# Per-head 64-row matmuls in the RWKV chunk recurrence and in the sample-state products

A Trainium2 kernel in raw Bass, reviewed for correctness before it was run.

## The reference

~~~python
import math
import jax, jax.numpy as jnp
from jax import lax
import numpy as np
D_MODEL = 1024
BATCH = 1
SEQ = 512
DEPTH = 2
DEC_BATCH = 8
DEC_SEQ = 4
PAST_LEN = 1024
PAGE_SIZE = 128
N_BRANCH = 4
D_BR = D_MODEL // N_BRANCH
HEAD_DIM = 64
N_HEADS = D_BR // HEAD_DIM
CONV_W = 3
POOL_WINDOWS = (2, 4, 8, 16)
POOL_GROUP = D_BR // len(POOL_WINDOWS)
POOL_CTX = max(POOL_WINDOWS) - 1
RANK_W = D_MODEL // 16
RANK_A = D_MODEL // 16
RANK_G = D_MODEL // 8
D_CONV_IN = 3 * D_BR
D_RWKV_IN = 3 * D_BR + RANK_W + RANK_A + RANK_G
D_POOL_IN = D_BR
D_SB_IN = 3 * D_BR
D_IN = D_CONV_IN + D_RWKV_IN + D_POOL_IN + D_SB_IN
IN_SPLITS = (D_CONV_IN, D_CONV_IN + D_RWKV_IN, D_CONV_IN + D_RWKV_IN + D_POOL_IN)
RWKV_SPLITS = (D_BR, 2 * D_BR, 3 * D_BR, 3 * D_BR + RANK_W, 3 * D_BR + RANK_W + RANK_A)
D_FF = ((8 * D_MODEL // 3 + 127) // 128) * 128
N_MOD = 9
SB_BLOCK = 128
SB_BIAS_INIT = -8.0
EPS = 1e-6
LNX_EPS = 64e-5
kernel_name = 'hybrid_conv_rwkv7_pool_stickbreak_step'
def rmsnorm(x, g):
    xf = x.astype(jnp.float32)
    y = xf * lax.rsqrt(jnp.mean(xf * xf, axis=-1, keepdims=True) + EPS)
    return (y * g.astype(jnp.float32)).astype(x.dtype)
def heads(t):
    return t.reshape(t.shape[:-1] + (N_HEADS, HEAD_DIM)).astype(jnp.float32)
def swiglu(u, w_up, w_down):
    h = u @ w_up
    a, b = jnp.split(h, 2, axis=-1)
    return (jax.nn.silu(a) * b) @ w_down
def short_conv_mixer(p, conv_prev, conv_w):
    b_gate, c_gate, xv = jnp.split(p, 3, axis=-1)
    z = c_gate * xv
    z_ext = jnp.concatenate([conv_prev.astype(z.dtype), z], axis=1)
    T = z.shape[1]
    y = conv_w[0] * z_ext[:, 0:T]
    for i in range(1, CONV_W):
        y = y + conv_w[i] * z_ext[:, i:i + T]
    return b_gate * y, z_ext[:, -(CONV_W - 1):]
def rwkv7_mixer(p, shift_prev, wkv_prev, mu, w0, w_w2, a0, w_a2, w_g2, k_k, k_a, r_k, lnx_g, lnx_b):
    B, T, _ = p.shape
    p_prev = jnp.concatenate([shift_prev[:, None, :].astype(p.dtype), p[:, :-1]], axis=1)
    xs = p + (p_prev - p) * mu
    r, k, v, wd, ad, gd = jnp.split(xs, RWKV_SPLITS, axis=-1)
    w_log = -jax.nn.softplus(-(w0 + jnp.tanh(wd) @ w_w2)) - 0.5
    decay = jnp.exp(-jnp.exp(w_log.astype(jnp.float32)))
    a = jax.nn.sigmoid(a0 + ad @ w_a2)
    g = jax.nn.sigmoid(gd) @ w_g2
    kk = heads(k * k_k)
    kk = kk / jnp.maximum(jnp.sqrt(jnp.sum(kk * kk, axis=-1, keepdims=True)), 1e-12)
    k = k * (1.0 + (a - 1.0) * k_a)
    r_h, w_h, k_h, v_h, a_h = heads(r), heads(decay), heads(k), heads(v), heads(a)
    def step(S, inp):
        r_t, w_t, k_t, v_t, kk_t, a_t = inp
        sa = jnp.einsum('bhij,bhj->bhi', S, -kk_t)
        S = (S * w_t[:, :, None, :] + sa[..., None] * (kk_t * a_t)[:, :, None, :]
             + v_t[..., None] * k_t[:, :, None, :])
        return S, jnp.einsum('bhij,bhj->bhi', S, r_t)
    seq = tuple(jnp.moveaxis(t, 1, 0) for t in (r_h, w_h, k_h, v_h, kk, a_h))
    S_last, y = lax.scan(step, wkv_prev.astype(jnp.float32), seq)
    y = jnp.moveaxis(y, 0, 1)
    mean = jnp.mean(y, axis=-1, keepdims=True)
    var = jnp.mean(jnp.square(y - mean), axis=-1, keepdims=True)
    y = (y - mean) * lax.rsqrt(var + LNX_EPS) * heads(lnx_g) + heads(lnx_b)
    bonus = jnp.sum(r_h * k_h * heads(r_k), axis=-1, keepdims=True) * v_h
    out = (y + bonus).reshape(B, T, D_BR).astype(p.dtype) * g
    return out, p[:, -1], S_last
def pool_mixer(p, pool_prev, pos0, w_pool, pool_scale):
    B, T, _ = p.shape
    z_ext = jnp.concatenate([pool_prev.astype(p.dtype), p], axis=1).astype(jnp.float32)
    cs = jnp.concatenate([jnp.zeros((B, 1, D_BR), jnp.float32), jnp.cumsum(z_ext, axis=1)], axis=1)
    pos = pos0 + jnp.arange(T)
    outs = []
    for gi, w in enumerate(POOL_WINDOWS):
        sl = slice(gi * POOL_GROUP, (gi + 1) * POOL_GROUP)
        s = cs[:, POOL_CTX + 1:POOL_CTX + 1 + T, sl] - cs[:, POOL_CTX + 1 - w:POOL_CTX + 1 - w + T, sl]
        cnt = jnp.minimum(w, pos + 1).astype(jnp.float32)[None, :, None]
        outs.append(s / cnt - z_ext[:, POOL_CTX:, sl])
    d = jnp.stack(outs, axis=2).astype(p.dtype)
    y = jnp.einsum('btgc,gcd->btgd', d, w_pool).reshape(B, T, D_BR) * pool_scale
    return y, z_ext[:, -POOL_CTX:].astype(p.dtype)
def stick_breaking(q, k, v, qpos, kpos, sb_bias):
    z = jnp.einsum('bqhd,bkhd->bhqk', q.astype(jnp.float32), k.astype(jnp.float32)) * (HEAD_DIM ** -0.5)
    z = z + sb_bias.astype(jnp.float32)[None, :, None, None]
    causal = kpos[None, :] < qpos[:, None]
    log_keep = jnp.where(causal, jax.nn.log_sigmoid(-z), 0.0)
    after = lax.cumsum(log_keep, axis=3, reverse=True) - log_keep
    A = jnp.where(causal, jnp.exp(jax.nn.log_sigmoid(z) + after), 0.0)
    return jnp.einsum('bhqk,bkhd->bqhd', A, v.astype(jnp.float32)).astype(v.dtype)
def sb_attention(q, k_all, v_all, pos0, sb_bias):
    B, T, H, d = q.shape
    kpos = jnp.arange(k_all.shape[1])
    qpos = pos0 + jnp.arange(T)
    blk = SB_BLOCK if T % SB_BLOCK == 0 else T
    nb = T // blk
    qb = jnp.moveaxis(q.reshape(B, nb, blk, H, d), 1, 0)
    pb = qpos.reshape(nb, blk)
    o = lax.map(lambda args: stick_breaking(args[0], k_all, v_all, args[1], kpos, sb_bias), (qb, pb))
    return jnp.moveaxis(o, 0, 1).reshape(B, T, H * d)
def trunk_layer(l, x, c, pos0, k_past, v_past, conv_prev, shift_prev, wkv_prev, pool_prev, P):
    B, T, D = x.shape
    mod = (jax.nn.silu(c) @ P['ada_w'][l] + P['ada_b'][l]).reshape(B, N_MOD, D)
    sh1, sc1, g1, sh2, sc2, g2, sh3, sc3, g3 = [mod[:, i][:, None, :] for i in range(N_MOD)]
    ng = P['norm_g'][l]
    u = rmsnorm(x, ng[0]) * (1.0 + sc1) + sh1
    x = x + 0.5 * g1 * swiglu(u, P['w_ffn_up'][l, 0], P['w_ffn_down'][l, 0])
    u = rmsnorm(x, ng[1]) * (1.0 + sc2) + sh2
    proj = u @ P['w_in'][l]
    p_conv, p_rwkv, p_pool, p_sb = jnp.split(proj, IN_SPLITS, axis=-1)
    y_a, conv_new = short_conv_mixer(p_conv, conv_prev, P['conv_w'][l])
    y_b, shift_new, wkv_new = rwkv7_mixer(
        p_rwkv, shift_prev, wkv_prev, P['rwkv_mu'][l], P['rwkv_w0'][l], P['rwkv_w2'][l],
        P['rwkv_a0'][l], P['rwkv_a2'][l], P['rwkv_g2'][l], P['rwkv_k_k'][l], P['rwkv_k_a'][l],
        P['rwkv_r_k'][l], P['rwkv_lnx_g'][l], P['rwkv_lnx_b'][l])
    y_c, pool_new = pool_mixer(p_pool, pool_prev, pos0, P['pool_w'][l], P['pool_scale'][l])
    q, k, v = jnp.split(p_sb, 3, axis=-1)
    q = rmsnorm(q.reshape(B, T, N_HEADS, HEAD_DIM), P['q_norm_g'][l])
    k = rmsnorm(k.reshape(B, T, N_HEADS, HEAD_DIM), P['k_norm_g'][l])
    v = v.reshape(B, T, N_HEADS, HEAD_DIM)
    k_all = jnp.concatenate([k_past.astype(k.dtype), k], axis=1)
    v_all = jnp.concatenate([v_past.astype(v.dtype), v], axis=1)
    y_d = sb_attention(q, k_all, v_all, pos0, P['sb_bias'][l])
    merged = jnp.zeros_like(x)
    for i, y_i in enumerate((y_a, y_b, y_c, y_d)):
        merged = merged + jax.nn.sigmoid(u @ P['w_gate'][l, i]) * (y_i @ P['w_branch'][l, i])
    x = x + g2 * (merged @ P['w_out'][l])
    u = rmsnorm(x, ng[2]) * (1.0 + sc3) + sh3
    x = x + 0.5 * g3 * swiglu(u, P['w_ffn_up'][l, 1], P['w_ffn_down'][l, 1])
    return x, (k, v, conv_new, shift_new, wkv_new, pool_new)
def setup_inputs(seed: int = 0) -> dict:
    key = jax.random.key(seed)
    keys = list(jax.random.split(key, 48))
    f32 = jnp.float32
    L = DEPTH
    def nrm(shape, scale):
        return jax.random.normal(keys.pop(), shape, f32) * scale
    def near(shape, base):
        return base + nrm(shape, 0.02)
    n_pages = PAST_LEN // PAGE_SIZE
    n_used = DEC_BATCH * n_pages
    n_phys = (n_used * 5 + 3) // 4
    page_table = jax.random.permutation(keys.pop(), n_phys)[:n_used].reshape(DEC_BATCH, n_pages).astype(jnp.int32)
    return {
        'x_prompt': nrm((BATCH, SEQ, D_MODEL), 1.0),
        'x_sample': nrm((DEC_BATCH, DEC_SEQ, D_MODEL), 1.0),
        'c_prompt': nrm((BATCH, D_MODEL), 1.0),
        'c_sample': nrm((DEC_BATCH, D_MODEL), 1.0),
        'cache_k': nrm((L, n_phys, PAGE_SIZE, N_HEADS, HEAD_DIM), 1.0),
        'cache_v': nrm((L, n_phys, PAGE_SIZE, N_HEADS, HEAD_DIM), 1.0),
        'page_table': page_table,
        'state_conv': nrm((L, DEC_BATCH, CONV_W - 1, D_BR), 0.5),
        'state_shift': nrm((L, DEC_BATCH, D_RWKV_IN), 0.5),
        'state_wkv': nrm((L, DEC_BATCH, N_HEADS, HEAD_DIM, HEAD_DIM), 0.5),
        'state_pool': nrm((L, DEC_BATCH, POOL_CTX, D_BR), 0.5),
        'ada_w': nrm((L, D_MODEL, N_MOD * D_MODEL), 0.5 * D_MODEL ** -0.5),
        'ada_b': nrm((L, N_MOD * D_MODEL), 0.02),
        'norm_g': near((L, 3, D_MODEL), 1.0),
        'w_ffn_up': nrm((L, 2, D_MODEL, 2 * D_FF), D_MODEL ** -0.5),
        'w_ffn_down': nrm((L, 2, D_FF, D_MODEL), D_FF ** -0.5),
        'w_in': nrm((L, D_MODEL, D_IN), D_MODEL ** -0.5),
        'conv_w': nrm((L, CONV_W, D_BR), CONV_W ** -0.5),
        'rwkv_mu': jax.random.uniform(keys.pop(), (L, D_RWKV_IN), f32),
        'rwkv_w0': nrm((L, D_BR), 1.0),
        'rwkv_w2': nrm((L, RANK_W, D_BR), 0.1 * RANK_W ** -0.5),
        'rwkv_a0': nrm((L, D_BR), 0.1),
        'rwkv_a2': nrm((L, RANK_A, D_BR), RANK_A ** -0.5),
        'rwkv_g2': nrm((L, RANK_G, D_BR), RANK_G ** -0.5),
        'rwkv_k_k': near((L, D_BR), 0.85),
        'rwkv_k_a': near((L, D_BR), 1.0),
        'rwkv_r_k': nrm((L, D_BR), 0.1),
        'rwkv_lnx_g': near((L, D_BR), 1.0),
        'rwkv_lnx_b': nrm((L, D_BR), 0.02),
        'pool_w': nrm((L, len(POOL_WINDOWS), POOL_GROUP, POOL_GROUP), POOL_GROUP ** -0.5),
        'pool_scale': near((L, D_BR), 1.0),
        'q_norm_g': near((L, HEAD_DIM), 1.0),
        'k_norm_g': near((L, HEAD_DIM), 1.0),
        'sb_bias': SB_BIAS_INIT + nrm((L, N_HEADS), 0.5),
        'w_gate': nrm((L, N_BRANCH, D_MODEL, D_MODEL), D_MODEL ** -0.5),
        'w_branch': nrm((L, N_BRANCH, D_BR, D_MODEL), D_BR ** -0.5),
        'w_out': nrm((L, D_MODEL, D_MODEL), D_MODEL ** -0.5),
    }
def reference(x_prompt, x_sample, c_prompt, c_sample, cache_k, cache_v, page_table,
              state_conv, state_shift, state_wkv, state_pool,
              ada_w, ada_b, norm_g, w_ffn_up, w_ffn_down, w_in, conv_w,
              rwkv_mu, rwkv_w0, rwkv_w2, rwkv_a0, rwkv_a2, rwkv_g2, rwkv_k_k, rwkv_k_a, rwkv_r_k,
              rwkv_lnx_g, rwkv_lnx_b, pool_w, pool_scale, q_norm_g, k_norm_g, sb_bias,
              w_gate, w_branch, w_out):
    P = {'ada_w': ada_w, 'ada_b': ada_b, 'norm_g': norm_g, 'w_ffn_up': w_ffn_up,
         'w_ffn_down': w_ffn_down, 'w_in': w_in, 'conv_w': conv_w, 'rwkv_mu': rwkv_mu,
         'rwkv_w0': rwkv_w0, 'rwkv_w2': rwkv_w2, 'rwkv_a0': rwkv_a0, 'rwkv_a2': rwkv_a2,
         'rwkv_g2': rwkv_g2, 'rwkv_k_k': rwkv_k_k, 'rwkv_k_a': rwkv_k_a, 'rwkv_r_k': rwkv_r_k,
         'rwkv_lnx_g': rwkv_lnx_g, 'rwkv_lnx_b': rwkv_lnx_b, 'pool_w': pool_w,
         'pool_scale': pool_scale, 'q_norm_g': q_norm_g, 'k_norm_g': k_norm_g, 'sb_bias': sb_bias,
         'w_gate': w_gate, 'w_branch': w_branch, 'w_out': w_out}
    bp = x_prompt.shape[0]
    bs = x_sample.shape[0]
    n_pages = page_table.shape[1]
    past_len = n_pages * PAGE_SIZE
    dt = x_prompt.dtype
    hp, hs = x_prompt, x_sample
    new_p = [[] for _ in range(6)]
    new_s = [[] for _ in range(6)]
    for l in range(DEPTH):
        hp, st_p = trunk_layer(
            l, hp, c_prompt, 0,
            jnp.zeros((bp, 0, N_HEADS, HEAD_DIM), dt), jnp.zeros((bp, 0, N_HEADS, HEAD_DIM), dt),
            jnp.zeros((bp, CONV_W - 1, D_BR), dt), jnp.zeros((bp, D_RWKV_IN), dt),
            jnp.zeros((bp, N_HEADS, HEAD_DIM, HEAD_DIM), jnp.float32),
            jnp.zeros((bp, POOL_CTX, D_BR), dt), P)
        k_past = cache_k[l][page_table].reshape(bs, past_len, N_HEADS, HEAD_DIM)
        v_past = cache_v[l][page_table].reshape(bs, past_len, N_HEADS, HEAD_DIM)
        hs, st_s = trunk_layer(l, hs, c_sample, past_len, k_past, v_past, state_conv[l],
                               state_shift[l], state_wkv[l], state_pool[l], P)
        for lst, a in zip(new_p, st_p):
            lst.append(a)
        for lst, a in zip(new_s, st_s):
            lst.append(a)
    k_prompt, v_prompt, conv_prompt, shift_prompt, wkv_prompt, pool_prompt = [jnp.stack(a, axis=0) for a in new_p]
    k_sample, v_sample, conv_sample, shift_sample, wkv_sample, pool_sample = [jnp.stack(a, axis=0) for a in new_s]
    return (hp, hs, k_prompt, v_prompt, conv_prompt, shift_prompt, wkv_prompt, pool_prompt,
            k_sample, v_sample, conv_sample, shift_sample, wkv_sample, pool_sample)
_drawn_inputs = setup_inputs
def setup_inputs(seed=0):
    import zlib
    import numpy as np
    out = dict(_drawn_inputs(seed))
    spreads = {}
    factors = {'cache_k': 8.0,
     'cache_v': 8.0,
     'rwkv_w2': 4.05,
     'rwkv_k_k': 8.0,
     'rwkv_lnx_g': 8.0,
     'rwkv_lnx_b': 8.0,
     'pool_scale': 8.0,
     'q_norm_g': 8.0,
     'k_norm_g': 2.812,
     'sb_bias': 6.499}
    for name, (base, spread) in spreads.items():
        noise = np.random.default_rng([zlib.crc32(name.encode()), seed]).standard_normal(out[name].shape)
        drawn = base * np.exp(spread * noise) if base else spread * noise
        out[name] = __import__('jax').numpy.asarray(drawn.astype(out[name].dtype))
    for name, factor in factors.items():
        out[name] = (out[name] * factor).astype(out[name].dtype)
    return out
~~~

## The kernel before

This version passed the check below.

Parts that the change does not touch are left out, as marked.

~~~python
from contextlib import ExitStack
import numpy as np
import concourse.bass as bass
from concourse import mybir
F32 = mybir.dt.float32
I32 = mybir.dt.int32
ALU = mybir.AluOpType
ACT = mybir.ActivationFunctionType
P = 128
D_MODEL, DEPTH = 1024, 2
KT = D_MODEL // P
TP, NSEQ, TD = 512, 8, 4
TS = NSEQ * TD
T = TP + TS
HALF = T // 2
NTT = TP // P
D_BR, HD, NH = 256, 64, 4
FF = 2816
FT = FF // P
DOWN_K = FT // 2
D_IN = 2816
NIN = D_IN // P
PAGE, NPAGE, NPHYS = 128, 8, 80
CH = 64
EPS, LNX_EPS = 1e-6, 64e-5
WINDOWS = (2, 4, 8, 16)
CTX = 15
R = 4
PANEL = 2048
NEG = -1e30
P_CONV, P_POOL, P_RWKV, P_Q, P_K, P_V = 0, 6, 8, 16, 18, 20
IN_FROM = (8, 9, 10, 7, 0, 1, 2, 3, 4, 5, 6)
IN_ORDER = (8, 9, 10, 3, 0, 1, 2, 4, 5, 6, 7)
IDENT, ONES, BIAS = 0, P, 2 * P
MASKS = BIAS + 4
# ... lines 36 to 39 left out
NEWM, NEWN = S4U + 3 * TS, S4U + 4 * TS
OWNB = S4U + 5 * TS
SCANM = OWNB + 4
INVC = SCANM + T
SEQM = INVC + 32
NCST = SEQM + NSEQ
# ... lines 46 to 77 left out
NVEC = 128
W2A2, G2, PBD = 132, 132 + 256, 132 + 512
SCONV = PBD + 256
SSHIFT = SCONV + 2 * NSEQ * 2
SPOOL = SSHIFT + 8 * NSEQ
SWKV = SPOOL + 2 * NSEQ * CTX
SBR = SWKV + 2 * NSEQ * HD
NLP = SBR + 1
U0 = (0, 8, 24)
SUM_BANK = (3, 3, 6)
# ... lines 88 to 92 left out
SEG = {0: (0, 0, 512), 1: (1, 0, 384), 2: (2, 0, 256), 3: (1, 384, 128)}
OFF = {kt: 512 * b + c for kt, (b, c, _) in SEG.items()}
BRANCH_ORDER = (2, 0, 3, 1)
BRANCH_ROWS = (4, 0, 6)
FILLS = 48
ADA_FIRST, ADA_UP = 8, 28
CHUNK = 4
assert ADA_FIRST + ADA_UP == 9 * CHUNK
ADA_AT = [[] for _ in range(FT)]
for _i in range(ADA_UP):
    ADA_AT[3 * (_i // CHUNK) + (min(_i % CHUNK, 2) if _i < 6 * CHUNK else _i % CHUNK)].append(_i)
UP_PLACE = [q + sum(len(a) for a in ADA_AT[0:q]) for q in range(FT)]
ADA_PLACE = {i: UP_PLACE[q] + 1 + j for q in range(FT) for j, i in enumerate(ADA_AT[q])}
CHUNK_DONE = {q: a[-1] // CHUNK + 2 for q, a in enumerate(ADA_AT) if a[-1] % CHUNK == CHUNK - 1}
DOWN_CHUNKS = ((0, 4), (4, 4), (8, 3))
DOWN = 4 * len(DOWN_CHUNKS)
SEVEN = ("down0", "out", "down1")
SEVEN_CHUNKS = (DOWN_CHUNKS, ((0, 4),), DOWN_CHUNKS)
STAGES = [("ada", ADA_FIRST, ADA_FIRST), ("up0", FT + ADA_UP, FT + ADA_UP),
# ... lines 112 to 121 left out
PARTS = _at
# ... lines 123 to 126 left out
TURNS_AT = {("in", 4): (0,), ("in", 8): (1, 2), ("in", 9): (3,), ("in", 10): (4,), ("gate", 0): (5,),
# ... lines 128 to 147 left out
VEC_LINKS, ACT_LINKS, RW_LINKS = 145, 15, 5
# ... lines 149 to 153 left out
def build(nc, xT, cT, cst_d, lp_d, pages_d, w_ada, w_up, w_down, w_in, w_gate, w_branch, w_out,
          cache_d, o_y, o_k, o_v, o_conv, o_shift, o_wkv, o_pool):
    ctx = ExitStack()
    with ctx:
        def sb(name, shape, dt=F32):
            return ctx.enter_context(nc.sbuf_tensor(name, shape, dt))
        def signal(name, per_layer, credit=0, unit=1):
            return Signal(ctx.enter_context(nc.semaphore(name)), per_layer, credit, unit)
# ... lines 162 to 191 left out
        CR = 4 * 1024
# ... lines 193 to 211 left out
        NZ = 1280
# ... lines 213 to 278 left out
        ps = ctx.enter_context(nc.psum_tensor("ps", [P, 8, 512], F32))
# ... lines 280 to 285 left out
        def panel_wait(engine, l, stage, i):
            n = load_number(l, stage, i)
            engine.wait_ge(loaded[n % R].sem, loaded[n % R].upto(0, n // R + 1))
            return n % R
        def slot(h):
            return 2 * (h % 2) + h // 2
        def squares(k):
# ... lines 293 to 382 left out
        RW_PE, RW_DVE, RW_ACT = 10 + 2 * 3 + 1, 8 + 2 * 2 + 1, 6 + 2
# ... lines 384 to 405 left out
        def _(sp_):
# ... lines 407 to 436 left out
            for l in range(DEPTH):
                sp_.wait_ge(mix_done.sem, mix_done.upto(l, 0))
                sp_.wait_ge(wkv_stored.sem, wkv_stored.upto(l, 0))
                for stage, n, _ in STAGES:
                    for i in range(n):
# ... lines 442 to 445 left out
                        if stage == "ada" and i == 2:
                            if l == 0:
                                sp_.dma_start(cst[:, 0:MASKS], cst_d[:, 0:MASKS]).then_inc(const_loaded.sem, 16)
                            sp_.dma_start(lp[:, 0:NVEC], lp_d[l][:, 0:NVEC]).then_inc(lp_loaded.sem, 16)
                        if stage == "up0" and i == 3:
                            if l == 0:
                                sp_.dma_start(cst[:, MASKS:NCST], cst_d[:, MASKS:NCST]).then_inc(mask_loaded.sem, 16)
                            sp_.dma_start(lp[:, NVEC:NLP], lp_d[l][:, NVEC:NLP]).then_inc(lp_rest_loaded.sem, 16)
                        if stage == "in" and i == 4:
                            if l == 0:
# ... lines 456 to 470 left out
        def _(pool):
            pool.dma_start(pages[:, :], pages_d).then_inc(pages_loaded.sem, 16)
            pool.wait_ge(pages_loaded.sem, 16)
            for l in range(DEPTH):
# ... lines 475 to 482 left out
                def block_sums(stage, place, unit, n):
                    slot, sums = panel_wait(pool, l, stage, place), wsum[unit % 2][:, :, 0:n]
                    w = ring[:, slot, 0:512 * n].rearrange("p (k m) -> p k m", k=2 * n)
                    a11, a12, a21, a22 = w[:, 0:n, 0:P], w[:, n:2 * n, 0:P], w[:, 0:n, P:256], w[:, n:2 * n, P:256]
# ... lines 487 to 516 left out
        def _(pe_):
            def mm(out, lhsT, rhs, start=True, stop=True, skip=False):
                return nc.tensor.matmul(out, lhsT, rhs, start=start, stop=stop, skip_group_check=skip)
            def cmat(at, n=P, rows=P):
# ... lines 521 to 563 left out
            def ffn(l, f):
                if f:
                    sum_squares(l, 2)
                else:
                    for n in range(ADA_FIRST):
# ... lines 569 to 573 left out
                        if n % CHUNK == CHUNK - 1:
                            turn_modulation(l, n // CHUNK)
                def product(bank, w, v, first, frees=False, u0=None):
                    for k in range(4):
                        if u0 is not None:
# ... lines 579 to 583 left out
                for q in range(FT):
# ... lines 585 to 588 left out
                    def w(k0, m0):
                        return lambda k: ring[:, s, (k0 + k) * 256 + m0:(k0 + k) * 256 + m0 + P]
                    def tok(k0, n0):
                        return lambda k: u[:, k0 + k, n0:n0 + HALF]
                    def ws_(i):
# ... lines 594 to 633 left out
            def seven(l, d):
# ... lines 635 to 657 left out
                for p in range(4):
                    for c, (k0, n) in enumerate(chunks):
# ... lines 660 to 663 left out
                        def w(half, m0):
                            at = half * n * 256 + m0
                            return lambda k: ring[:, s, at + k * 256:at + k * 256 + P]
                        def tok(half, n0):
                            return lambda k: proj[:, half * half_rows + k0 + k, n0:n0 + HALF]
                        def ws_(i):
                            return lambda k: sums[:, i, k, :]
                        def ts_(i):
                            return lambda k: out_sum(i, k) if d == 1 else hid_sum(c, i, k)
                        def product(j, w, v, frees=False):
                            if c == 0:
                                free_bank(p, j)
# ... lines 676 to 699 left out
                        pe_.wait_ge(w_sums.sem, w_sums.upto(l, 4 * unit + 4))
                        product(6, ws_(3), tok(1, HALF), frees=True)
            def last_gates(l):
                def product(bank, w, v, first, frees=False):
                    for k in range(4):
                        m = mm(ps[:, bank, 0:HALF], w(k), v(k), start=first and k == 0, stop=k == 3, skip=True)
                        if frees and k == 0:
                            m.then_inc(part.sem, 1)
                    m.then_inc(wi_pe.sem, 1)
                for p in range(4):
                    unit = unit_of("gate_b", p)
                    s, sums = panel(l, "gate_b", 2 * p), wsum[unit % 2]
                    def w(k0, m0):
                        return lambda k: ring[:, s, (k0 + k) * 256 + m0:(k0 + k) * 256 + m0 + P]
                    def tok(k0, n0):
                        return lambda k: u[:, k0 + k, n0:n0 + HALF]
                    def ws_(i):
# ... lines 717 to 719 left out
                    if p:
                        pe_.wait_ge(gb_act.sem, gb_act.upto(l, 5 * (p - 1) + 2))
                    product(0, w(0, 0), tok(0, 0), True)
                    pe_.wait_ge(w_sums.sem, w_sums.upto(l, 4 * unit + 3))
                    pe_.wait_ge(g_sums.sem, g_sums.upto(l, 2))
# ... lines 725 to 727 left out
                    pe_.wait_ge(gb_act.sem, gb_act.upto(l, 5 * p + 1))
                    product(0, w(4, 0), tok(4, 0), False)
                    pe_.wait_ge(g_sums.sem, g_sums.upto(l, 5))
                    pe_.wait_ge(gb_dve.sem, gb_dve.upto(l, 5 * p + 1))
                    product(1, ws_(2), ts_(2), False)
                    if p:
                        pe_.wait_ge(gb_dve.sem, gb_dve.upto(l, 5 * (p - 1) + 5))
                    product(2, ws_(0), ts_(0), True)
                    pe_.wait_ge(gb_dve.sem, gb_dve.upto(l, 5 * p + 2))
                    pe_.wait_ge(w_sums.sem, w_sums.upto(l, 4 * unit + 4))
                    product(1, w(4, P), ts_(3), False)
                    pe_.wait_ge(gb_dve.sem, gb_dve.upto(l, 5 * p + 3))
                    product(2, ws_(3), tok(4, HALF), False, frees=True)
                    pe_.wait_ge(mix_done.sem, mix_done.upto(l, 1))
                    if p:
# ... lines 743 to 747 left out
            for l in range(DEPTH):
# ... lines 749 to 792 left out
                def fill(f, a=0, b=10):
                    g, c, hf = f // 4, f // 2 % 2, f % 2
                    slots = [load_number(l, "gate", 2 * g + i) % R for i in range(2)]
                    cols = slice(hf * HALF, hf * HALF + HALF)
                    for j in range(a, b):
                        gate = j < KT
                        if j in (0, KT) and f % 4 == 0:
                            panel(l, "gate", 2 * g + j // KT)
                        if j == 0:
# ... lines 802 to 814 left out
                def scores(h):
                    ft, po = h // 2, HD * (h % 2)
                    for kt in range(NTT):
                        b, c0, w = SEG[kt]
                        m = mm(ps[:, b, c0:c0 + w], proj[po:po + HD, P_K + ft, kt * P:kt * P + P],
                               proj[po:po + HD, P_Q + ft, kt * P:TP])
                    m.then_inc(at_pe.sem, 1)
                def group(j):
                    return slice(32 * j, 32 * j + 32)
                def cache_scores(turn):
                    odd, hf = turn // 2, turn % 2
                    for j in range(4):
                        pe_.wait_ge(cache_loaded[j].sem, cache_loaded[j].upto(l, 4 * (turn + 1)))
                    for f2 in range(2):
                        for j in range(4):
                            m = mm(ps[group(j), 6 + hf, :], qs[:, 2 * odd + f2, group(j)],
                                   cache[:, j, :, f2 * P:f2 * P + P], start=odd == 0 and f2 == 0,
                                   stop=odd == 1 and f2 == 1, skip=True)
                            if f2:
                                m.then_inc(cache_used.sem, 1)
                def new_scores():
                    for n in range(4):
                        m = mm(ps[:, 7, 0:TS], qs[:, n, :], proj[:, P_K + n % 2, TP:T], start=n == 0,
                               stop=n == 3, skip=True)
                    m.then_inc(se_pe.sem, 1)
                def cache_values(turn):
# ... lines 841 to 843 left out
                    for pg in range(4):
                        for j in range(4):
                            m = mm(ps[group(j), 6, odd * 256:odd * 256 + 256], keyT[:, 4 * hf + pg, group(j)],
                                   cache[:, j, pg, :], start=False, stop=turn == 3 and pg == 3, skip=True)
                            if pg == 3:
                                m.then_inc(cache_used.sem, 1)
# ... lines 850 to 852 left out
                halves_in(15, 17)
                for h in range(NH):
                    po = HD * (h % 2)
                    pe_.wait_ge(at_dve.sem, at_dve.upto(l, 3 * h + 2))
                    def within(kt):
                        b, c0, w = SEG[kt]
                        mm(ps[:, b, c0:c0 + w], cmat(TRI), sp[:, OFF[kt]:OFF[kt] + w], start=True, stop=kt == NTT - 1,
                           skip=True)
                    def behind(kt):
                        b, c0, w = SEG[kt]
                        return mm(ps[:, b, c0 + P:c0 + w], cmat(CAUS if kt else ONES),
                                  sp[:, OFF[kt + 1]:OFF[kt + 1] + w - P], start=False, stop=True, skip=True)
                    within(3)
                    within(0)
# ... lines 867 to 873 left out
                    halves_in(3 * h + 17, 3 * h + 18)
                    if h < NH - 1:
                        pe_.wait_ge(at_dve.sem, at_dve.upto(l, 3 * h + 3))
                        scores(h + 1)
# ... lines 878 to 881 left out
                    for kt in (3, 2, 1, 0):
                        w = SEG[kt][2]
                        m = mm(ps[po:po + HD, 3, TP - w:TP], vtok[:, kt, h * HD:h * HD + HD],
                               sa[:, OFF[kt]:OFF[kt] + w], start=kt == 3, stop=kt == 0, skip=True)
                    m.then_inc(at_pe.sem, 1)
                    if h < NH - 1:
                        halves_in(3 * h + 18, 3 * h + 20)
                halves_in(27, 28)
# ... lines 890 to 896 left out
                for j in range(4):
                    m = mm(ps[group(j), 6, :], newT[0:TS, group(j)], across(vtok[0:TS, 4, :], 2), start=True,
                           stop=False, skip=True)
                m.then_inc(se_pe.sem, 1)
                for turn in range(4):
# ... lines 902 to 909 left out
                for ft in range(2):
                    m = tile(ft, lp[:, PBD:PBD + 256], ft * P, pd, ft, 1)
                m.then_inc(pool_pe.sem, 1)
                halves_in(42, 44)
# ... lines 914 to 916 left out
                def low_rank(b, rows, ft):
                    for hf in range(2):
                        c = slice(hf * HALF, hf * HALF + HALF)
                        m = mm(ps[:, 2 * b + hf, 0:HALF], lp[rows, W2A2 + ft * P:W2A2 + ft * P + P], xt2[rows, 0, c])
                    return m
                pe_.wait_ge(rp_act.sem, rp_act.upto(l, 2))
                pe_.wait_ge(se_dve.sem, se_dve.upto(l, 6))
                for ft in range(2):
                    low_rank(ft, slice(64, 128), ft)
                low_rank(3, slice(0, 64), 0).then_inc(rp_pe.sem, 1)
                fills(2, 3)
                pe_.wait_ge(rp_act.sem, rp_act.upto(l, 4))
                low_rank(3, slice(0, 64), 1)
                for ft in range(2):
                    m = tile(ft, lp[:, G2:G2 + 256], ft * P, xt2, 1, 1)
                m.then_inc(rp_pe.sem, 1)
                fills(3, 4)
# ... lines 934 to 944 left out
                def by_chunk(b, lhsT, rhs):
                    for h in range(NH):
                        for c in range(2):
                            rows = slice(CH * c, CH * c + CH)
                            m = mm(ps[rows, b, h * CH:h * CH + CH], lhsT[rows, h, :], rhs[rows, h, :])
                    return m
                def by_channel(b, n, lhsT, rhs):
                    for ft in range(2):
                        for c in range(2):
                            for q in range(2):
                                r, rows, at = slice(HD * q, HD * q + HD), slice(CH * c, CH * c + CH), n * P + ft * CH
                                m = mm(ps[rows, b + q, at:at + CH], lhsT[r, ft, rows], rhs[r, ft, rows])
                    return m
                def turn_chunks(b, v):
                    for h in range(NH):
                        for c in range(2):
                            rows = slice(CH * c, CH * c + CH)
                            m = mm(ps[rows, b, h * CH:h * CH + CH], v[rows, h, :],
                                   cst[rows, IDENT + CH * c:IDENT + CH * c + CH])
                    return m
                def small(n, lhsT, rhs):
                    for ft in range(2):
                        for q in range(2):
                            r, at = slice(HD * q, HD * q + HD), n * 2 * TS + ft * TS
                            m = mm(ps[0:TS, q, at:at + TS], lhsT[r, ft, 0:TS], rhs[r, ft, 0:TS])
                    return m
                def small_heads(b, lhsT, rhs):
                    for h in range(NH):
                        m = mm(ps[0:TS, b, h * TS:h * TS + TS], lhsT[0:TS, h, 0:TS], rhs[0:TS, h, 0:TS])
                    return m
                for tt in range(NTT):
# ... lines 976 to 981 left out
                    pe_.wait_ge(rw_dve.sem, tile_dve(1))
                    by_channel(0, 0, Bt, At)
                    by_channel(0, 1, At, Bt).then_inc(rw_pe.sem, 1)
                    by_channel(2, 0, Kt_, At)
                    by_channel(2, 1, Bt, Rt)
                    for ft in range(2):
                        nc.tensor.transpose(ps[:, 7, ft * P:ft * P + P], Bp[:, ft, :], cmat(IDENT))
                        nc.tensor.transpose(ps[:, 7, 256 + ft * P:256 + ft * P + P], Kp[:, ft, :], cmat(IDENT))
                    for ft in range(2):
                        m = nc.tensor.transpose(ps[:, 6, ft * P:ft * P + P], stmp[:, ft, :], cmat(IDENT))
                    m.then_inc(rw_pe.sem, 1)
                    piece(0)
                    pe_.wait_ge(rw_dve.sem, tile_dve(2))
                    by_chunk(0, MB, MA)
                    by_chunk(1, MA, MB).then_inc(rw_pe.sem, 1)
                    piece(1)
                    pe_.wait_ge(rw_act.sem, tile_act(2))
                    pe_.wait_ge(rw_dve.sem, tile_dve(3))
                    by_chunk(0, MD, ME)
                    by_chunk(1, MD, MC)
                    by_chunk(7, MC, MD).then_inc(rw_pe.sem, 1)
                    piece(2)
                    pe_.wait_ge(rw_act.sem, tile_act(3))
                    pe_.wait_ge(rw_dve.sem, tile_dve(4))
                    by_chunk(0, MB, MF)
                    by_channel(2, 1, Kt_, Rt)
                    by_chunk(1, MA, MB).then_inc(rw_pe.sem, 1)
                    piece(3)
                    pe_.wait_ge(rw_act.sem, tile_act(4))
                    pe_.wait_ge(rw_dve.sem, tile_dve(5))
                    by_chunk(0, MC, ME).then_inc(rw_pe.sem, 1)
                    piece(4)
                    pe_.wait_ge(rw_dve.sem, tile_dve(6))
                    for q, (ET, xa) in enumerate(((ET32, MF), (E64, ME))):
                        if q:
                            pe_.wait_ge(rw_dve.sem, tile_dve(7))
                        by_chunk(0, ET, xa)
                        turn_chunks(1, xa).then_inc(rw_pe.sem, 1)
                        piece(5 + 2 * q)
                        pe_.wait_ge(rw_act.sem, tile_act(5 + q))
                        by_chunk(2 if q else 7, MB, MA).then_inc(rw_pe.sem, 1)
                        piece(6 + 2 * q)
                    for c in range(2):
                        rows = slice(CH * c, CH * c + CH)
                        pe_.wait_ge(rw_dve.sem, tile_dve(8 + 2 * c))
                        for ft in range(2):
                            for h in (2 * ft, 2 * ft + 1):
                                mm(ps[rows, 0, h * HD:h * HD + HD], LakT[rows, slot(h), :],
                                   vt[rows, h * HD:h * HD + HD], start=h % 2 == 0, stop=False, skip=True)
                            m = mm(ps[rows, 0, ft * P:ft * P + P], At[:, ft, rows], sbd[:, ft, :],
                                   start=False, skip=True)
                        m.then_inc(rw_pe.sem, 1)
                        for ft in range(2):
                            mm(ps[:, 6 + c, 256 + ft * CH:256 + ft * CH + CH], sbd[:, ft, :], Rt[:, ft, rows],
                               start=ft == 0, stop=False, skip=True)
                        piece(9 + 3 * c)
                        pe_.wait_ge(rw_act.sem, tile_act(7 + c))
                        for h in range(NH):
                            m = mm(ps[rows, 1, h * HD:h * HD + HD], MF[rows, slot(h), :],
                                   r0[rows, h * HD:h * HD + HD])
                        m.then_inc(rw_pe.sem, 1)
                        piece(10 + 3 * c)
                        pe_.wait_ge(rw_dve.sem, tile_dve(9 + 2 * c))
                        for ft in range(2):
                            c2 = slice(ft * P, ft * P + P)
                            mm(ps[:, 3, c2], bptok[rows, c2], sat[rows, c2], stop=False)
                            m = mm(ps[:, 3, c2], kptok[rows, c2], vt[rows, c2], start=False)
                        m.then_inc(rw_pe.sem, 1)
                        if c == 0:
                            piece(11)
                    for v, w in ((sat, MrbT), (vt, MrkT)):
                        for h in range(NH):
                            ft, po = h // 2, HD * (h % 2)
                            for c in range(2):
                                rows, at = slice(CH * c, CH * c + CH), 256 + ft * CH
                                m = mm(ps[po:po + HD, 6 + c, at:at + CH], v[rows, h * HD:h * HD + HD],
                                       w[rows, slot(h), :], start=False, stop=v is vt, skip=True)
                    m.then_inc(rw_pe.sem, 1)
                    piece(14)
                    piece(15)
                pe_.wait_ge(rs_dve.sem, rs_dve.upto(l, 1))
                pe_.wait_ge(rw_dve.sem, rw_dve.upto(l, rw_dve.per_layer))
                small(0, Bt, At)
                small(1, At, Bt)
                small(2, Kt_, At)
                small(3, Bt, Rt)
                small(4, Kt_, Rt)
                for ft in range(2):
                    nc.tensor.transpose(ps[0:TS, 2, ft * P:ft * P + P], Bp[:, ft, 0:TS], cmat(IDENT))
                    nc.tensor.transpose(ps[0:TS, 2, 256 + ft * P:256 + ft * P + P], Kp[:, ft, 0:TS],
                                        cmat(IDENT))
                for ft in range(2):
                    m = nc.tensor.transpose(ps[0:TS, 3, ft * P:ft * P + P], v_[:, ft, TP:T], cmat(IDENT))
                m.then_inc(rs_pe.sem, 1)
                fill(40)
                pe_.wait_ge(rs_dve.sem, rs_dve.upto(l, 2))
                pe_.wait_ge(rs_act.sem, rs_act.upto(l, 1))
                settled(6)
                m = small_heads(0, MA, MB)
                states = ps[:, 7, 0:4 * TS].rearrange("p (a f n) -> p a f n", a=2, f=2)
                for h in range(NH):
                    ft, po = h // 2, HD * (h % 2)
                    for s in range(NSEQ):
                        mm(states[po:po + HD, :, ft, s * TD:s * TD + TD],
                           lp[po:po + HD, SWKV + (ft * NSEQ + s) * HD:SWKV + (ft * NSEQ + s) * HD + HD],
                           ARt[po:po + HD, :, ft, s * TD:s * TD + TD], start=h < 2 and s == 0, stop=False, skip=True)
                for h in range(NH):
                    ft, po = h // 2, HD * (h % 2)
                    m = mm(ps[po:po + HD, 7, ft * TS:ft * TS + TS], vt[0:TS, h * HD:h * HD + HD],
                           LakT[0:TS, slot(h), 0:TS], start=False, skip=True)
                m.then_inc(rs_pe.sem, 1)
                fill(41, 0, 5)
                pe_.wait_ge(rs_dve.sem, rs_dve.upto(l, 3))
                settled(6)
                small_heads(0, MD, ME)
                for ft in range(2):
                    m = nc.tensor.transpose(ps[0:TS, 2, ft * P:ft * P + P], stmp[:, ft, 0:TS], cmat(IDENT))
                m.then_inc(rs_pe.sem, 1)
                fill(41, 5, 10)
                pe_.wait_ge(rs_dve.sem, rs_dve.upto(l, 4))
                pe_.wait_ge(rs_act.sem, rs_act.upto(l, 2))
                settled(6)
                for h in range(NH):
                    m = mm(ps[0:TS, 1, h * HD:h * HD + HD], MF[0:TS, slot(h), 0:TS], r0[0:TS, h * HD:h * HD + HD])
                m.then_inc(rs_pe.sem, 1)
                fill(42, 0, 5)
                pe_.wait_ge(rs_act.sem, rs_act.upto(l, 3))
                for h in range(NH):
                    ft, po = h // 2, HD * (h % 2)
                    o, c2 = ps[po:po + HD, 7, 2 * TS + ft * TS:2 * TS + ft * TS + TS], slice(h * HD, h * HD + HD)
                    mm(o, sat[0:TS, c2], MrbT[0:TS, slot(h), 0:TS], start=False, stop=False, skip=True)
                    m = mm(o, vt[0:TS, c2], MrkT[0:TS, slot(h), 0:TS], start=False, skip=True)
                m.then_inc(rs_pe.sem, 1)
                for q in range(2):
                    pe_.wait_ge(rs_dve.sem, rs_dve.upto(l, 5 + q))
                    for h in range(NH):
                        ft, po = h // 2, HD * (h % 2)
                        lhs = (bptok, kptok)[q][0:TS, h * HD:h * HD + HD]
                        m = mm(ps[po:po + HD, 2 + ft, :], lhs, sam[0:TS, :, h * HD:h * HD + HD],
                               start=q == 0, stop=q == 1, skip=True)
                    m.then_inc(rs_pe.sem, 1)
                    if q == 0:
                        fill(42, 5, 10)
                        fill(43)
                    else:
                        fill(44)
                for n in range(2):
                    pe_.wait_ge(gn_dve.sem, gn_dve.upto(l, n + 1))
                    for ft in range(2):
                        m = tile(ft, cmat(BLK), 0, yb if n == 0 else e2, ft, 1)
                    m.then_inc(gn_pe.sem, 1)
# ... lines 1133 to 1138 left out
        def _(act):
            own = [0]
            def link(layer, ins):
                own[0] += 1
                ins.then_inc(act_own.sem, 1)
                act.wait_ge(act_own.sem, act_own.upto(layer, own[0]))
            def f(out, in_, func, **kw):
                return nc.scalar.activation(out, in_, func, **kw)
# ... lines 1147 to 1152 left out
            def square(l, n, k, tile):
                act.wait_ge(x_done.sem, x_done.upto(l, 8 * n - 7 + k if n or l else 0))
                if k == 0 and (l or n):
                    act.wait_ge(sum_done.sem, sum_done.upto(l, n))
                if k >= 3:
# ... lines 1158 to 1193 left out
            def ffn(l, n):
                norm(l, 2 * n)
                for q in range(FT):
                    unit, bx = n * FT + q, 3 * (q % 2)
                    if n == 0 and q - 1 in CHUNK_DONE:
                        copy_modulation(l, CHUNK * CHUNK_DONE[q - 1] + CHUNK - 1)
                    act.wait_ge(wi_pe.sem, wi_pe.upto(l, 7 * unit_of(f"up{n}", 0) + up_product(q, "M1")))
# ... lines 1201 to 1213 left out
            for l in range(DEPTH):
                own[0] = 0
                ffn(l, 0)
                norm(l, 1)
# ... lines 1218 to 1247 left out
                log1p_exp(zb[:, :], sa[:, :], None).then_inc(at_act.sem, 1)
                for h in range(NH):
                    act.wait_ge(at_dve.sem, at_dve.upto(l, 3 * h + 3))
                    f(sa[:, :], sa[:, :], ACT.Exp).then_inc(at_act.sem, 1)
                    if h < NH - 1:
                        act.wait_ge(at_dve.sem, at_dve.upto(l, 3 * h + 4))
                        act.wait_ge(at_pe.sem, at_pe.upto(l, 3 * h + 4))
                        log1p_exp(zb[:, :], sa[:, :], None).then_inc(at_act.sem, 1)
                    else:
                        act.wait_ge(at_pe.sem, at_pe.upto(l, 3 * NH))
                    po = HD * (h % 2)
                    f(y[po:po + HD, 6 + h // 2, 0:TP], ps[po:po + HD, 3, :], ACT.Copy).then_inc(at_act.sem, 1)
                    if h == 2:
                        act.wait_ge(se_dve.sem, se_dve.upto(l, 2))
# ... lines 1262 to 1307 left out
                for tt in range(NTT):
# ... lines 1309 to 1315 left out
                    f(turned, ps[:, 7, :], ACT.Copy)
                    f(vt, ps[:, 6, 0:256], ACT.Copy).then_inc(rw_act.sem, 1)
                    act.wait_ge(rw_pe.sem, tile_pe(3))
                    f(flat(MD), ps[:, 1, 0:256], ACT.Copy).then_inc(rw_act.sem, 1)
# ... lines 1320 to 1331 left out
                    for c in range(2):
                        rows = slice(CH * c, CH * c + CH)
                        act.wait_ge(rw_pe.sem, tile_pe(11 + 3 * c))
                        f(r0[rows, :], ps[rows, 0, 0:256], ACT.Copy).then_inc(rw_act.sem, 1)
# ... lines 1336 to 1338 left out
                f(turned[0:TS, :], ps[0:TS, 2, :], ACT.Copy)
                f(vt[0:TS, :], ps[0:TS, 3, 0:256], ACT.Copy).then_inc(rs_act.sem, 1)
                gates(40, 41)
                act.wait_ge(rs_pe.sem, rs_pe.upto(l, 3))
                f(r0[0:TS, :], ps[0:TS, 2, 0:256], ACT.Copy).then_inc(rs_act.sem, 1)
                gates(41, 42)
                act.wait_ge(rs_pe.sem, rs_pe.upto(l, 4))
                f(sat[0:TS, :], ps[0:TS, 1, 0:256], ACT.Copy).then_inc(rs_act.sem, 1)
                gates(42, 46)
                act.wait_ge(gn_pe.sem, gn_pe.upto(l, 2))
# ... lines 1349 to 1353 left out
                act.wait_ge(wkv_ready.sem, wkv_ready.upto(l, 1))
                act.dma_start(o_wkv[l, :, :, 1:9, :], lp[:, SWKV:SWKV + 2 * NSEQ * HD].rearrange(
                    "p (f s i) -> p f s i", f=2, s=NSEQ)).then_inc(wkv_stored.sem, 16)
                for q in range(2):
                    rows = slice(HD * q, HD * q + HD)
                    act.dma_start(o_wkv[l, rows, :, 0, :], sbd[rows, :, rows])\
                        .then_inc(wkv_stored.sem, 16)
                for p in range(4):
# ... lines 1362 to 1377 left out
                ffn(l, 1)
                assert own[0] == ACT_LINKS, ("ACT_LINKS", own[0])
        @block.vector
        def _(dve):
            V = nc.vector
            own = [0]
            def link(layer, ins):
                own[0] = own[0] + 1
                ins.then_inc(vec.sem, 1)
                dve.wait_ge(vec.sem, vec.upto(layer, own[0]))
            def tt_(out, a, b, op):
                return V.tensor_tensor(out, a, b, op)
# ... lines 1390 to 1393 left out
            MUL, ADD, SUB, MAX = ALU.mult, ALU.add, ALU.subtract, ALU.max
# ... lines 1395 to 1399 left out
            def norm(l, n):
                if l == 0 and n == 0:
                    for k in range(1, 6):
                        add_squares(l, n, k)
# ... lines 1404 to 1555 left out
            def pooling(l):
# ... lines 1557 to 1565 left out
                V.tensor_copy(so_pool[:, :, CTX:].rearrange("p f (s t) -> p f s t", s=NSEQ),
                              pes[:, :, :, TD:TD + CTX]).then_inc(so_ready.sem, 1)
                s2, s4 = y[:, 2:4, :], y[:, 0:2, :]
                s8, s16 = masked_room[:, 0:T], rtail[:, 0:512]
# ... lines 1570 to 1757 left out
            def rwkv_pre(l):
# ... lines 1759 to 1762 left out
                V.tensor_copy(so_shift[:, :, 1:9], sh[:, :, TP:T].rearrange(
                    "p f (s t) -> p f s t", s=NSEQ)[:, :, :, TD - 1]).then_inc(so_ready.sem, 1)
                merges(l, 0, 1)
                dve.wait_ge(so_ready.sem, so_ready.upto(l, 3))
# ... lines 1767 to 1817 left out
            def rwkv_tiles(l):
                for tt in range(NTT):
# ... lines 1820 to 1865 left out
                    for ch in range(2):
# ... lines 1867 to 1870 left out
                        tile_pe(12 + 3 * ch)
                        V.tensor_copy(sat[rows, :], ps[rows, 1, 0:256]).then_inc(rw_dve.sem, 1)
                        if ch == 0:
                            merge(4)
# ... lines 1875 to 1886 left out
            def rwkv_sample(l):
# ... lines 1888 to 1895 left out
                ends = e1[:, :, TP:T].rearrange("p f (s t) -> p f s t", s=NSEQ)[:, :, :, TD - 1]
                scaled(l, slice(TP, T), TS, (pends, ends), NSEQ).then_inc(rs_dve.sem, 1)
                merges(l, 39, 40)
                dve.wait_ge(rs_pe.sem, rs_pe.upto(l, 1))
# ... lines 1900 to 1914 left out
                seqm = over(cst[0:TS, SEQM:SEQM + NSEQ], 256)
                tt_(sam[0:TS], across(sat[0:TS, :], NSEQ), seqm, MUL).then_inc(rs_dve.sem, 1)
                dve.wait_ge(rs_pe.sem, rs_pe.upto(l, 5))
                V.tensor_copy(yb[:, :, TP:T], ps[:, 7, 2 * TS:4 * TS].rearrange("p (f n) -> p f n", f=2))
                dve.wait_ge(rs_pe.sem, rs_pe.upto(l, 6))
                tt_(sam[0:TS], across(vt[0:TS, :], NSEQ), seqm, MUL).then_inc(rs_dve.sem, 1)
                st = lp[:, SWKV:SWKV + 2 * NSEQ * HD].rearrange("p (f s i) -> p f s i", f=2, s=NSEQ)
                link(l, tt_(st, st, pends.unsqueeze(3).to_broadcast([P, 2, NSEQ, HD]), MUL))
# ... lines 1923 to 2036 left out
def kernel(**a):
# ... lines 2038 to 2040 left out
    L = DEPTH
# ... lines 2042 to 2049 left out
    for l in range(L):
        vecs = [a["ada_b"][l], a["norm_g"][l].reshape(-1), a["rwkv_mu"][l], a["conv_w"][l].reshape(-1),
                a["rwkv_w0"][l], a["rwkv_a0"][l], a["rwkv_k_k"][l], a["rwkv_k_a"][l], a["rwkv_r_k"][l],
                a["rwkv_lnx_g"][l], a["rwkv_lnx_b"][l], a["pool_scale"][l],
                np.tile(a["q_norm_g"][l], 2), np.tile(a["k_norm_g"][l], 2)]
# ... lines 2055 to 2064 left out
        cols.append(np.tile(np.repeat(a["sb_bias"][l].reshape(NH), TD), NSEQ)[:, None])
# ... lines 2066 to 2090 left out
    ins = [nc.dram_tensor(k, v.shape, mybir.dt.from_np(v.dtype), kind="ExternalInput").ap()
           for k, v in arrays.items()]
    outp = [nc.dram_tensor(k, s, F32, kind="ExternalOutput").ap() for k, s in outs.items()]
# ... lines 2094 to 2112 left out
~~~

## The change

The state `sbd` is block-diagonal by head, so a 128-row product against it spends half its work on zeros. The change splits those products into one 64×64 matmul per head, touching only the diagonal blocks. It splits the state-update product in bank 3 the same way. It also reorders the sample-state products so that neighbouring matmuls use different quarters of the PE array and can overlap.

~~~diff
--- before.py
+++ after.py
@@ -1023,17 +1023,19 @@
                         piece(6 + 2 * q)
                     for c in range(2):
                         rows = slice(CH * c, CH * c + CH)
                         pe_.wait_ge(rw_dve.sem, tile_dve(8 + 2 * c))
-                        for ft in range(2):
-                            for h in (2 * ft, 2 * ft + 1):
-                                mm(ps[rows, 0, h * HD:h * HD + HD], LakT[rows, slot(h), :],
-                                   vt[rows, h * HD:h * HD + HD], start=h % 2 == 0, stop=False, skip=True)
-                            m = mm(ps[rows, 0, ft * P:ft * P + P], At[:, ft, rows], sbd[:, ft, :],
+                        for h in range(NH):
+                            mm(ps[rows, 0, h * HD:h * HD + HD], LakT[rows, slot(h), :],
+                               vt[rows, h * HD:h * HD + HD], start=h == 0, stop=False, skip=True)
+                        for h in range(NH):
+                            ft, own = h // 2, slice(HD * (h % 2), HD * (h % 2) + HD)
+                            m = mm(ps[rows, 0, h * HD:h * HD + HD], At[own, ft, rows], sbd[own, ft, own],
                                    start=False, skip=True)
                         m.then_inc(rw_pe.sem, 1)
-                        for ft in range(2):
-                            mm(ps[:, 6 + c, 256 + ft * CH:256 + ft * CH + CH], sbd[:, ft, :], Rt[:, ft, rows],
+                        for h in range(NH):
+                            ft, own = h // 2, slice(HD * (h % 2), HD * (h % 2) + HD)
+                            mm(ps[own, 6 + c, 256 + ft * CH:256 + ft * CH + CH], sbd[own, ft, own], Rt[own, ft, rows],
                                start=ft == 0, stop=False, skip=True)
                         piece(9 + 3 * c)
                         pe_.wait_ge(rw_act.sem, tile_act(7 + c))
                         for h in range(NH):
@@ -1041,12 +1043,13 @@
                                    r0[rows, h * HD:h * HD + HD])
                         m.then_inc(rw_pe.sem, 1)
                         piece(10 + 3 * c)
                         pe_.wait_ge(rw_dve.sem, tile_dve(9 + 2 * c))
-                        for ft in range(2):
-                            c2 = slice(ft * P, ft * P + P)
-                            mm(ps[:, 3, c2], bptok[rows, c2], sat[rows, c2], stop=False)
-                            m = mm(ps[:, 3, c2], kptok[rows, c2], vt[rows, c2], start=False)
+                        for tok, v in ((bptok, sat), (kptok, vt)):
+                            for h in range(NH):
+                                own, c2 = slice(HD * (h % 2), HD * (h % 2) + HD), slice(h * HD, h * HD + HD)
+                                m = mm(ps[own, 3, c2], tok[rows, c2], v[rows, c2], start=v is sat and h < 2,
+                                       stop=v is vt, skip=True)
                         m.then_inc(rw_pe.sem, 1)
                         if c == 0:
                             piece(11)
                     for v, w in ((sat, MrbT), (vt, MrkT)):
@@ -1078,14 +1081,14 @@
                 pe_.wait_ge(rs_act.sem, rs_act.upto(l, 1))
                 settled(6)
                 m = small_heads(0, MA, MB)
                 states = ps[:, 7, 0:4 * TS].rearrange("p (a f n) -> p a f n", a=2, f=2)
-                for h in range(NH):
-                    ft, po = h // 2, HD * (h % 2)
+                for ft in range(2):
                     for s in range(NSEQ):
-                        mm(states[po:po + HD, :, ft, s * TD:s * TD + TD],
-                           lp[po:po + HD, SWKV + (ft * NSEQ + s) * HD:SWKV + (ft * NSEQ + s) * HD + HD],
-                           ARt[po:po + HD, :, ft, s * TD:s * TD + TD], start=h < 2 and s == 0, stop=False, skip=True)
+                        at = SWKV + (ft * NSEQ + s) * HD
+                        for own in (slice(0, HD), slice(HD, P)):
+                            mm(states[own, :, ft, s * TD:s * TD + TD], lp[own, at:at + HD],
+                               ARt[own, :, ft, s * TD:s * TD + TD], start=ft == 0 and s == 0, stop=False, skip=True)
                 for h in range(NH):
                     ft, po = h // 2, HD * (h % 2)
                     m = mm(ps[po:po + HD, 7, ft * TS:ft * TS + TS], vt[0:TS, h * HD:h * HD + HD],
                            LakT[0:TS, slot(h), 0:TS], start=False, skip=True)
~~~

## The check

The check is the build for the chip, then a run in the instruction-level simulator with its race detector on. The run must end, and the outputs must be finite and agree with the reference within bounds. The ways it can end:

A. it passes
B. a data race: two accesses to the same memory (SBUF, PSUM or DRAM) that nothing orders, a PSUM bank conflict among them
C. a semaphore race: a wait that different increments can meet, or an increment or clear that is not ordered with a wait and can change what the wait sees
D. deadlock or hang: instructions wait on each other for ever, whether the build finds the cycle, the simulator stops, or the run times out
E. NaN or inf turns up in an output or on the way
F. wrong values: finite, but they differ from the reference by more than the check allows
G. a read of memory that was never written or still holds another tile's data, or an access out of bounds
H. the build refuses the kernel: no space, an operand or instruction that the hardware rules do not allow, or a check of the builder such as low-precision accumulation
I. the chip stops the program with an error

## The review, before the run

**Semaphore counts.** Every `m.then_inc(rw_pe.sem, 1)` still fires once per group, on the last matmul. The unincremented `Rt` group was unincremented before. `RW_PE`, `tile_dve` and `tile_act` indices are unchanged. No wait gains or loses a partner.

**Algebra.** `At[own, ft, rows]` against `sbd[own, ft, own]` keeps exactly the diagonal block that the old 128-row product used. The `Rt` product and `tok[rows, c2]` against `v[rows, c2]` do too. Column `h * HD` equals `ft * P + HD * (h % 2)`, so destinations match.

**Accumulation bits.**
- Bank 0: only `h == 0` starts and clears the two quadrants of `rows`. Heads 1 to 3 find clear bits and overwrite, then the `At` products add.
- Bank 6+c: `start=ft == 0` fires once for each `own`, in disjoint quadrants. Heads 2 and 3 overwrite clear columns.
- Bank 3: `start=v is sat and h < 2` fires once per partition half. The `kptok` pass accumulates.
- Bank 7 `states`: `ft == 0 and s == 0` for each half matches the old `h < 2 and s == 0`.

**Bank 3 off-diagonals.** These blocks are no longer written by this product. If the hidden DVE update reads all 128 columns, it sees what `by_channel(2, ...)` left there in the same tile, which is finite. The new PE reads and the `o_wkv` store use only diagonal blocks of `sbd`. NaN or wrong values look unlikely.

**Names.** `own` and `tok` in the PE body are locals. The list `own = [0]` belongs to the ACT and DVE functions, and `def tok` is nested in other helpers.

**Legality.** A 64-row operand at partition 64 with output at partition 0 already occurs in `by_channel`.

**PE array tiles.** This is the doubtful place. A matmul with K=64 uses the row tile given by its operand's start partition. The Trainium skill's PSUM page says that two TensorE writes from different row tiles of one tiling mode into the same bank and 32-partition quadrant raise a collision. Software must keep them apart. The TensorE page says that tiles in different row groups overlap, starting about 4 ns apart, so program order alone does not separate them.

The existing code respects this:
- `by_channel` and `small` send row tile `q` to banks `b + q` and `q`. The unusual `slot(h)` ordering matches that placement.
- `by_chunk` and `turn_chunks` pair row tile `c` with output quadrants `c`.
- The final `MrbT`/`MrkT` products send row tile `c` to bank `6 + c`.
- The old `At` product used all 128 rows, so it could not overlap the `LakT` matmuls.

The new `At` loop breaks the pattern. For c = 0, all four outputs are partitions 0–63 of bank 0. Heads 0 and 2 read rows 0–63, and heads 1 and 3 read rows 64–127. Adjacent matmuls therefore come from different row tiles in the same 64×64 mode, with the same bank and quadrants and no wait between them.

For c = 1, the last `LakT` matmul uses row tile 64 and `At` head 0 uses row tile 0, both into partitions 64–127 of bank 0. For c = 0, `At` head 1 also adds to the addresses that `LakT` head 1 wrote from the other row tile. Disjoint columns do not help, because the conflict is per bank and quadrant.

The other new groups are safe. `Rt` and `states` pair row tile with output half. Within one `c`, the bank 3 group uses one row tile, and semaphore waits separate the two trips.

One counterpoint: the old kernel followed 64-row `states` writes with 32-row `LakT` writes into bank 7 and passed. Those differ in tiling mode, so that does not clear the new case. The remaining doubt is whether the detector models row-tile overlap within the PE.

**Least trusted:** `mm(ps[rows, 0, h * HD:h * HD + HD], At[own, ft, rows], sbd[own, ft, own], ...)`.

A 0.29, B 0.60, C 0.01, D 0.01, E 0.02, F 0.03, G 0.01, H 0.02, I 0.01

Forecast: B

## The result

The version failed with a data race.

~~~text
PsumBankConflict: PSUM bank conflict (core 0): PE WRITE(ps) and the earlier PE WRITE(ps) both use PSUM bank 0, partitions 0-31, and nothing orders them: the earlier instruction is PE instruction #2098 and engine PE is only synchronized with PE instructions through #2088. PSUM collision: two Tensor Engine matmuls from different row tiles (stationary operands at SBUF partitions 0 and 64, tiling mode 64x64) write the same PSUM bank quadrant (partitions 0-63 and 0-63) without ordering. The PE array runs different row tiles of one tiling mode concurrently; on trn2 this is NRT error 1004 (PSUM_COLLISION) at 4 or more fp32 columns per matmul and silently wrong sums at 1-2 columns. Order the two with a semaphore wait, or put them on different banks. (neuron-cc's scheduler fences such pairs, in a pass concourse does not run; Tile serializes the accesses to each PSUM bank.)
Prior Instruction I-8663 :  PE Matmult out=[dt.float32@ps_set:[[4096, 64], [1, 64]]] in=[dt.float32@rtail_set+256:[[788, 64], [1, 64]], dt.float32@ws_set+4352:[[10760, 64], [1, 64]]] start_tensor_calc=False stop_tensor_calc=True tile_size=(64, 64) tile_position=(0, 0) 
Current Instruction I-8664 :  PE Matmult out=[dt.float32@ps_set+64:[[4096, 64], [1, 64]]] in=[dt.float32@rtail_set+50752:[[788, 64], [1, 64]], dt.float32@ws_set+692992:[[10760, 64], [1, 64]]] start_tensor_calc=False stop_tensor_calc=True tile_size=(64, 64) tile_position=(64, 0) 
~~~

## The repair

A later version passed the same check. Against the failing version:

~~~diff
--- before.py
+++ after.py
@@ -1023,25 +1023,24 @@
                         piece(6 + 2 * q)
                     for c in range(2):
                         rows = slice(CH * c, CH * c + CH)
                         pe_.wait_ge(rw_dve.sem, tile_dve(8 + 2 * c))
                         for h in range(NH):
                             mm(ps[rows, 0, h * HD:h * HD + HD], LakT[rows, slot(h), :],
                                vt[rows, h * HD:h * HD + HD], start=h == 0, stop=False, skip=True)
                         for h in range(NH):
                             ft, own = h // 2, slice(HD * (h % 2), HD * (h % 2) + HD)
-                            m = mm(ps[rows, 0, h * HD:h * HD + HD], At[own, ft, rows], sbd[own, ft, own],
+                            mm(ps[own, 6 + c, 256 + ft * CH:256 + ft * CH + CH], sbd[own, ft, own], Rt[own, ft, rows],
+                               start=ft == 0, stop=False, skip=True)
+                        for ft in range(2):
+                            m = mm(ps[rows, 0, ft * P:ft * P + P], At[:, ft, rows], sbd[:, ft, :],
                                    start=False, skip=True)
                         m.then_inc(rw_pe.sem, 1)
-                        for h in range(NH):
-                            ft, own = h // 2, slice(HD * (h % 2), HD * (h % 2) + HD)
-                            mm(ps[own, 6 + c, 256 + ft * CH:256 + ft * CH + CH], sbd[own, ft, own], Rt[own, ft, rows],
-                               start=ft == 0, stop=False, skip=True)
                         piece(9 + 3 * c)
                         pe_.wait_ge(rw_act.sem, tile_act(7 + c))
                         for h in range(NH):
                             m = mm(ps[rows, 1, h * HD:h * HD + HD], MF[rows, slot(h), :],
                                    r0[rows, h * HD:h * HD + HD])
                         m.then_inc(rw_pe.sem, 1)
                         piece(10 + 3 * c)
                         pe_.wait_ge(rw_dve.sem, tile_dve(9 + 2 * c))
                         for tok, v in ((bptok, sat), (kptok, vt)):
~~~

## Why

**Fault.** It lies in the new loop over heads:

`m = mm(ps[rows, 0, h * HD:h * HD + HD], At[own, ft, rows], sbd[own, ft, own],`

Here `own` starts at partition 0 for even heads and at partition 64 for odd heads, so each matmul contracts 64 rows in row tile 0 or row tile 64. The output does not follow `own`. It is always `ps[rows, 0, ...]`, with `rows` fixed by `c`. Neighbouring heads therefore write the same two quadrants of bank 0 from different row tiles, with no wait between them.

**The message matches heads 0 and 1 at c = 0.**
- The outputs are `ps_set` and `ps_set+64`, both on partitions 0-63 of bank 0. These are columns 0-63 and 64-127, so h = 0 and h = 1, and partitions 0-63 mean c = 0.
- The operand in `rtail_set` moves from 256 to 50752. The difference is 50496 = 64 × 788 + 64, which is 64 partitions and 64 columns, as `sbd[own, ft, own]` moves.
- The operand in `ws_set` moves from 4352 to 692992. The difference is 688640 = 64 × 10760, which is 64 partitions and no columns, as `At[own, ft, rows]` moves.
- The tile positions are (0, 0) and (64, 0), both of tile size (64, 64).

The last wait before these matmuls is `pe_.wait_ge(rw_dve.sem, tile_dve(8 + 2 * c))`, which precedes the `LakT` loop. The checker therefore knows PE to be complete only through #2088, while the earlier writer is #2098. Issue order on one engine does not count as order between row tiles. Disjoint columns do not help either, because the check works by bank and quadrant.

The `c` loop holds further pairs of this kind. At c = 0, the `LakT` matmuls are in row tile 0 and odd heads of `At` are in row tile 64. At c = 1, the last `LakT` matmul is in row tile 64 and `At` head 0 is in row tile 0. The run stopped at one pair, so these were not reported.

**Repair.** The curing line is the return to

`m = mm(ps[rows, 0, ft * P:ft * P + P], At[:, ft, rows], sbd[:, ft, :],`

Each `At` product again contracts all 128 rows. There are no longer two row tiles among the `At` matmuls, and none is left to pair with `LakT` in the same 64x64 mode. This removes the pairs that the message describes rather than hiding them from the checker. It gives up the 64-row split for this one product. The passing run also shows that the off-diagonal blocks of `sbd` remain harmless, since this product reads them again.

The `Rt` matmuls moved in front of the `At` matmuls with unchanged operands and flags. They write bank 6 + c, and row tile `own` goes to output half `own`, so they do not conflict among themselves. The version before the change issued `LakT` and full-row `At` products into bank 0 without them in between and passed. The move is therefore not shown to be necessary.

The split of bank 3 and the reordered `states` loop survive in the passing version and play no part. The same holds for `start=h == 0` in the separate `LakT` loop.

**Not settled.** The repair was run as a whole, not in parts. A semaphore wait between row tiles, or odd heads placed in another bank, is what the message suggests; both are not run. The message does not name the value of `tt`.

## On a chip

Harm on the chip is to be expected: the Trainium skill's PSUM page records that two TensorE writes from different row tiles of one tiling mode into one bank and quadrant raise error 1004 at four or more fp32 columns per matmul, and these have 64. The tool message says the same; no chip run of this kernel is shown.

## The review in hindsight

The review named the failing line and the right letter. The deciding step was to tabulate, for each group, the row tile against the output quadrant and bank: "Heads 0 and 2 read rows 0–63, and heads 1 and 3 read rows 64–127", all into partitions 0–63 of bank 0. That is the pair in the message.

Comparing with `by_channel`, `small` and the final `MrbT` products was equally useful. It showed that in those groups the old code sent each row tile to its own bank or quadrants, and that the old `At` product was exempt because it used all 128 rows.

Its clearances of the bank 3 split, the `Rt` group and the `states` reorder agree with the repair, which keeps all three and passes. The one doubt left open was whether the detector models overlap of row tiles within PE; it does.

## What to carry to other kernels

When a 128-row contraction is split into 64-row pieces, list for every piece the start partition of its stationary operand and the bank and quadrants of its output. Two pieces of one tiling mode with different row starts and a shared bank and quadrant need a semaphore wait or an explicit drain between them, different banks or quadrants, or the full-row product back as in this repair, even though one engine issues both and their columns are disjoint. Splits in which the output half follows the row half, or in which all pieces share one row tile between waits, passed here.
